# A change to a kernel

A Trainium2 kernel in Tile. Each change is traced through the code before it is run; then its result is given, and at the end why.

## The inputs

From the reference program:

~~~python
D_MODEL = 1024
BATCH = 1
SEQ = 128
DEPTH = 1
DEC_BATCH = 1
DEC_SEQ = 512
PAST_LEN = 256
GRID_W = 64
ML_HEADS = 4
ML_HEAD_DIM = D_MODEL // ML_HEADS
ML_WIDTH = ML_HEADS * ML_HEAD_DIM
DA_HEADS = 8
DA_HEAD_DIM = D_MODEL // (2 * DA_HEADS)
DA_V_DIM = 2 * DA_HEAD_DIM
DA_QK_WIDTH = 2 * DA_HEADS * DA_HEAD_DIM
DA_WIDTH = DA_HEADS * DA_V_DIM
D_FF = 2816
N_MOD = 9
N_GATE_COLS = 4 * ML_HEADS
CHUNK = 128
Q_BLOCK = 128
ROPE_BASE = 10000.0
EPS = 1e-6
IN_SIZES = (ML_WIDTH, ML_WIDTH, ML_WIDTH, ML_WIDTH, N_GATE_COLS,
            DA_QK_WIDTH, DA_QK_WIDTH, DA_WIDTH, D_MODEL, D_MODEL)
D_IN = 4 * ML_WIDTH + N_GATE_COLS + 2 * DA_QK_WIDTH + DA_WIDTH + 2 * D_MODEL
kernel_name = 'diffusion_hybrid_mlstm_diffattn_step'
~~~

The reference program's inputs, by name, type and shape:

~~~text
x_prompt: float32 [1, 128, 1024]
x_sample: float32 [1, 512, 1024]
c: float32 [1, 1024]
cache_k: float32 [1, 1, 256, 8, 2, 64]
cache_v: float32 [1, 1, 256, 8, 128]
state_C: float32 [1, 1, 2, 4, 256, 256]
state_n: float32 [1, 1, 2, 4, 256]
state_m: float32 [1, 1, 2, 4]
c_ctx: float32 [1024]
w_ada: float32 [1, 1024, 9216]
b_ada: float32 [1, 9216]
g_norm: float32 [1, 3, 1024]
ffn1_w1: float32 [1, 1024, 2816]
ffn1_w3: float32 [1, 1024, 2816]
ffn1_w2: float32 [1, 2816, 1024]
ffn2_w1: float32 [1, 1024, 2816]
ffn2_w3: float32 [1, 1024, 2816]
ffn2_w2: float32 [1, 2816, 1024]
w_in: float32 [1, 1024, 9232]
b_gate: float32 [1, 16]
g_qn: float32 [1, 64]
g_kn: float32 [1, 64]
lam_q1: float32 [1, 64]
lam_k1: float32 [1, 64]
lam_q2: float32 [1, 64]
lam_k2: float32 [1, 64]
g_sub: float32 [1, 128]
g_mh: float32 [1, 4, 256]
w_br_m: float32 [1, 1024, 1024]
w_br_d: float32 [1, 1024, 1024]
w_out: float32 [1, 1024, 1024]
~~~

## The kernel

This version passes the check below. Parts that the changes do not touch are left out, as marked.

~~~python
from contextlib import ExitStack, contextmanager
import concourse.bass as bass
import concourse.tile as tile
from concourse import mybir
from concourse._compat import with_exitstack
F32 = mybir.dt.float32
F32R = mybir.dt.float32r
BF16 = mybir.dt.bfloat16
AF = mybir.ActivationFunctionType
ALU = mybir.AluOpType
AX = mybir.AxisListType
PSUM = bass.MemoryType.PSUM
DRAM = bass.MemoryType.DRAM
D = 1024
F = 2816
NS = 512
NP = 128
T = NS + NP
HALF = T // 2
KT = D // 128
# ... lines 21 to 26 left out
def tile_trunk(ctx: ExitStack, tc: tile.TileContext, a: dict):
# ... lines 28 to 42 left out
    def act(*args, **kw):
        return placed(nc.scalar.activation(*args, **kw))
# ... lines 45 to 65 left out
    def natural_log_exp():
        tc.keep_in_program_order(nc.scalar.preload_act_table_set("natural_log_exp_and_others"))
    cp = ctx.enter_context(tc.tile_pool(name="const", bufs=1))
    rawp = ctx.enter_context(tc.tile_pool(name="raw", bufs=2))
    wp = ctx.enter_context(tc.tile_pool(name="wring", bufs=2))
    hp = ctx.enter_context(tc.tile_pool(name="hh", bufs=1))
    dp = ctx.enter_context(tc.tile_pool(name="scratch", bufs=1, space=DRAM))
    in_order = [True]
    def dma(out, in_):
        ins = nc.sync.dma_start(out=out, in_=in_)
        if in_order[0]:
            tc.keep_in_program_order(ins)
        return ins
    def load(pool, shape, src, **kw):
        t = pool.tile(shape, F32, **kw)
        dma(t, src)
        return t
    right = ExitStack()
    ntmp = right.enter_context(tc.tile_pool(name="ntmp", bufs=1, side="right"))
    def residual():
        stack = ExitStack()
        pool = stack.enter_context(tc.tile_pool(name="x1", bufs=1, side="right", reuse_waits="tile"))
# ... lines 88 to 108 left out
    def half(hf):
        return slice(hf * HALF, (hf + 1) * HALF)
    def load_raw(src):
        return load(rawp, [128, 2048], src, tag="raw", name="raw")
    def split_into(h, lo, src, raw=None):
        raw = load_raw(src) if raw is None else raw
# ... lines 115 to 117 left out
    def split_w(src, pool=None, tag="w", raw=None):
# ... lines 119 to 126 left out
    class Banks:
        def __init__(self, pool):
            self.pool, self.order = pool, list(range(8))
        def tile(self, shape, dtype, tag, name):
            i = self.order.pop(0)
            self.order.append(i)
            return self.pool.tile(shape, dtype, tag=f"b{i}", name=name)
# ... lines 134 to 137 left out
    def rstd_of(pool, ss, inv_n, shape, tag, bufs=1, ytag=None, ybufs=1):
# ... lines 139 to 174 left out
    def add_residual(x, ps, d, hf, gate):
        c0 = hf * HALF
        for s0, s1, j in SEGS[hf]:
            ins = stt(x[d][:, s0:s1], ps[:, s0 - c0 : s1 - c0], gate[:, d, j : j + 1], x[d][:, s0:s1], ALU.mult, ALU.add)
# ... lines 179 to 183 left out
    FIRST_GROUPS = ((0, 4), (4, 8), (8, FB))
    def acc_tile(psum):
        return psum.tile([128, 512], F32, tag="mm", name="ps_f")[:, :HALF]
    class Granule:
        def __init__(self, nk, fetch):
            self.nk, self.fetch = nk, fetch
        def load(self):
            self.raw = rawp.tile([128, 2048], F32, tag="raw", name="raw")[:, : 512 * self.nk].rearrange("p (k n) -> p k n", n=256)
            return self.fetch(self.raw)
        def two(self, pool, tag, n, bufs):
            return [pool.tile([128, n], F32R, tag=tag + c, name="w" + tag, bufs=bufs)[:, : n // 4 * self.nk] for c in "HL"]
        def parts(self, fp):
            nk, raw = self.nk, self.raw
            lo, hi = raw[:, :, 0:128], raw[:, :, 128:256]
            B, C = self.two(fp, "B", 1024, 2), self.two(fp, "C", 512, 3)
# ... lines 199 to 217 left out
    class Whole(Granule):
        def split(self, fp=None, t=None):
            flat = self.raw.rearrange("p k n -> p (k n)")
            n = 512 * self.nk
            if t is not None:
                pass
            elif fp is None:
                t = [((0, n, h),) for h in self.two(wp, "w", 2048, None)]
            else:
                B, C = ([fp.tile([128, m], F32R, tag=tag + c, name="w" + tag, bufs=b) for c in "HL"] for tag, m, b in (("B", 1024, 2), ("C", 512, 3)))
                t = [((0, 1024, B[i]), (1024, n, C[i])) for i in range(2)]
            for (c0, c1, lw) in t[1]:
                ((h0, h),) = [(p0, p) for p0, p1, p in t[0] if p0 <= c0 and c1 <= p1]
                h = h[:, c0 - h0 : c1 - h0]
                act(h, flat[:, c0:c1], AF.Copy)
                tt(vec, lw, flat[:, c0:c1], h.bitcast(F32), ALU.subtract)
            self.t = t
# ... lines 235 to 239 left out
    class Winograd:
        def operand_sums(self, pair):
# ... lines 242 to 245 left out
            places = {
# ... lines 247 to 283 left out
        def copy_of(self, p, tag, bufs=1):
# ... lines 285 to 287 left out
        def products(self, work, between, then=(), ahead=None, prepared=False, narrow=0):
# ... lines 289 to 294 left out
            if ahead is not None:
                with tc.issue_after(work[0][0].split_at):
                    work[1][0].parts(self.fp)
                with tc.issue_after(work[1][0].parts_at):
                    ahead()
            for i, (gr, A, done, used) in enumerate(work):
# ... lines 301 to 304 left out
                if i + 2 < n:
                    work[i + 2][0].load()
                elif then:
                    then[i + 2 - n].load()
                if not last and (i > 0 or ahead is None):
                    with tc.issue_after(gr.split_at):
                        work[i + 1][0].parts(self.fp)
# ... lines 312 to 316 left out
                act(Y, X, AF.Copy)
# ... lines 318 to 322 left out
                if not last:
                    work[i + 1][0].sums()
                elif then:
                    then[0].split()
# ... lines 327 to 350 left out
        def add(self, p, u):
            t = self.tmp.tile([128, HALF], F32, tag="nrt", name="t")
            tt(vec, t, p, u, ALU.add)
            return t
    class HalfStep(Winograd):
        def __init__(self, n, fp, tmp, psum, w1, w3, w2, summed):
            self.summed = summed
            self.fp, self.tmp, self.psum, self.w1, self.w3, self.w2 = fp, tmp, psum, w1, w3, w2
            hm = [hp.tile([128, 2, 2, 4, HALF], F32R, tag=t, name="hm") for t in ("hH", "hL")]
            self.part = {(0, 0): hm[0][:, 0], (1, 0): hm[0][:, 1], (1, 1): hm[1][:, 0], (0, 1): hm[1][:, 1]}
            self.g_dram = dp.tile([7, 128, 2, FB, HALF], F32, name=f"g_dram{n}")
            self.up = [
                Granule(4, lambda raw, src=src: dma(raw, src)) for b in range(1, FB) for src in (w1[b], w3[b])
# ... lines 364 to 372 left out
        def begin_gated(self, b):
            self.Q, n = (Q, 8) if b in self.summed else (PLAIN_Q, 4)
            self.SO = self.fp.tile([128, 8, HALF], F32, tag="SO", name="SO")[:, :n]
        def silu_tile(self, f, hf):
            return self.tmp.tile([128, HALF], F32, tag=("nsq", "nt")[f], name="s", bufs=2)
        def gate_plain(self, f, hf, p):
            s = self.silu_tile(f, hf)
            self.at_act = act(s, p[0], AF.Silu)
            tt(vec, self.SO[:, self.Q[f, hf]], p[1], s, ALU.mult)
        def store_g(self, SO, b):
            n = 4
            if b in self.summed:
                self.gated_sums(SO)
                n = 7
            for tag, c0, c1 in (("gA", 0, 4), ("gB", 4, 7)):
# ... lines 388 to 394 stand in the diff
        def gated_sums(self, SO):
            tt(vec, SO[:, S1], SO[:, A21], SO[:, A22], ALU.add)
            tt(vec, SO[:, S3], SO[:, A11], SO[:, A21], ALU.subtract)
            tt(vec, SO[:, S2], SO[:, S1], SO[:, A11], ALU.subtract)
            tt(vec, SO[:, S4], SO[:, A12], SO[:, S2], ALU.subtract)
        def up_done(self, b):
            box = {}
            def of_w1(f, hf, p, u):
                box[f, hf] = s = self.silu_tile(f, hf)
                if u is not None:
                    self.at_vec = tt(vec, s, p, u, ALU.add)
                    p = s
                act(s, p, AF.Silu)
            def of_w3(f, hf, p, u):
                if (f, hf) == (0, 0):
                    self.begin_gated(b)
                    box["SO"] = self.SO
                if u is not None:
                    p = self.add(p, u)
                self.at_vec = tt(vec, box["SO"][:, self.Q[f, hf]], p, box.pop((f, hf)), ALU.mult)
                if len(box) == 1:
                    self.store_g(box["SO"], b)
            return of_w1, of_w3
        def fetch_w2(self, b0, b1, j):
            def f(raw):
                n = b1 - b0
                for h in range(2):
                    ins = dma(raw[:, h * n : (h + 1) * n], self.w2[b0:b1, :, h, 256 * j : 256 * j + 256].rearrange("b p n -> p b n"))
                return ins.ins
# ... lines 424 to 429 left out
        def run_first(self, x, gate, final, between, ahead):
            work, up = self.work, self.ops
            down = {q: [Whole(b1 - b0, self.fetch_w2(b0, b1, j)) for j in range(4)] for q, (b0, b1) in enumerate(FIRST_GROUPS) if q != 1}
            at = [
# ... lines 434 to 437 left out
            def fetch(q, i, eng=nc.gpsimd):
                b0, b1 = FIRST_GROUPS[q]
                eng.dma_start(out=at[q][i][:, :, : b1 - b0].bitcast(F32), in_=self.g_dram[i, :, :, b0:b1, :])
            def moving(q, moves):
                return lambda i: fetch(q, moves[i]) if i in moves else None
            work[-1][3] = moving(0, {S1: 0, S2: 1, A12: 3, S3: 2})
            self.products(work, between, down[0][:2], ahead, prepared=True)
            x = x()
            def unit(q, j, f, hf):
# ... lines 447 to 449 left out
                for kh in range(2):
                    op = at[q][PLAIN_Q[kh, hf]]
                    for b in range(n):
                        w = [down[q][j].w(i, n * kh + b, f) for i in range(2)]
                        mm3(p, *w, op[:, 0, b], op[:, 1, b], kh + b == 0, kh == 1 and b == n - 1)
                self.at_vec = add_residual(x, p, 2 * j + f, hf, gate)
            def seven(j):
                def done(f, hf, p, u):
                    if u is not None:
                        p = self.add(p, u)
                    self.at_vec = add_residual(x, p, 2 * j + f, hf, gate)
                b0, b1 = FIRST_GROUPS[1]
                used = moving(2, {A11: 0, A12: 2, S3: 3} if j == 3 else {})
                return [Granule(b1 - b0, self.fetch_w2(b0, b1, j)), lambda i: at[1][i], done, used]
            mid = [seven(j) for j in range(4)]
            for j in range(4):
                loaded = (down[0][j + 2] if j < 2 else mid[j - 2][0]).load()
                if 0 < j:
# ... lines 468 to 474 stand in the diff
                for hf in range(2):
                    between(len(work) + j, hf)
                    for f in range(2):
                        unit(0, j, f, hf)
                    if (j, hf) == (3, 0):
                        fetch(1, A12)
                        fetch(1, S3)
# ... lines 482 to 488 stand in the diff
            self.products(mid, between_seven, down[2][:2], prepared=True)
            for j in range(4):
# ... lines 491 to 497 stand in the diff
                        unit(2, j, f, hf)
                        final(2 * j + f, hf)
            for j in range(1, 4):
                for f in range(2):
                    unit(2, j, f, 1)
                    final(2 * j + f, 1)
        def run(self, x, gate, final, ahead, aside):
# ... lines 505 to 507 left out
            down = [Whole(n, self.fetch_w2(0, n, j)) for j in range(4)]
            up = self.ops
            at = [[up[i] for i in (A11, S1, S2, A12)], [up[i] for i in (S3, S4, A22)], None]
            def fetch(q, i, eng=nc.sync):
                b0, b1 = ((0, n), *GROUPS)[q]
                eng.dma_start(out=at[q][i][:, :, : b1 - b0].bitcast(F32), in_=self.g_dram[i, :, :, b0:b1, :])
            work = self.up_work()
            work[-1][3] = lambda i: {A11: lambda: fetch(0, 0), S1: lambda: fetch(0, 1), S2: lambda: fetch(0, 2), A12: lambda: fetch(0, 3)}.get(i, nothing)()
            def between(i, at):
                if (i, at) == (0, 1):
                    with tc.issue_after(work[1][0].split_at):
                        aside(i, at)
                else:
                    aside(i, at)
            self.products(work, between, down[:2], ahead)
            at[1] += [self.fp.tile([128, 2, 4, HALF], F32R, tag=tag, name="op") for tag in ("gA", "SO")] + at[0][:2]
            x = x()
            def down_done(q, j):
                def done(f, hf, p, u):
# ... lines 527 to 529 left out
                    add_residual(x, p, d, hf, gate)
# ... lines 531 to 535 left out
                return done, used
            last = [
                [Granule(b1 - b0, self.fetch_w2(b0, b1, j)), lambda i, q=q: at[q][i], *down_done(q, j)]
                for q, (b0, b1) in zip((1, 2), GROUPS) for j in range(4)
            ]
            at[2] = at[0][2:] + at[1][:5]
            moves = {A11: S2, S1: A12, S2: S3, A12: A22, S3: S4}
            for j in range(4):
                ahead = down[j + 2] if j < 2 else last[j - 2][0]
                loaded = ahead.load()
                with tc.issue_after(loaded):
                    for i in ((A11, S1), (S2, A12), (S3,), ())[j]:
                        fetch(1, i)
                if j < 3:
                    down[j + 1].split()
                else:
                    last[0][0].parts(self.fp)
                    last[0][0].sums()
                for hf in range(2):
                    for f in range(2):
                        p = acc_tile(self.psum)
                        for kh in range(2):
                            op = at[0][PLAIN_Q[kh, hf]]
                            for b in range(n):
                                w = [down[j].w(i, n * kh + b, f) for i in range(2)]
                                mm3(p, *w, op[:, 0, b], op[:, 1, b], kh + b == 0, kh == 1 and b == n - 1)
                        add_residual(x, p, 2 * j + f, hf, gate)
# ... lines 563 to 565 left out
            def load_last(load=last[3][0].load):
                with tc.issue_after(load()):
# ... lines 568 to 571 left out
    csil_dram = dp.tile([2, D], F32, name="csil_dram")
# ... lines 573 to 575 left out
    class Columns:
        def __init__(self, n):
            self.todo, self.then, self.next, self.left = list(range(n)), {}, [], [8] * (n // 8)
        def place(self, n, csil, load, ahead=2):
            self.n, self.csil, self.load, self.ahead = n, csil, load, ahead
            self.fetch()
# ... lines 582 to 585 left out
        def tile(self, behind=None):
            self.n -= 1
            n, (raw, junk) = self.todo.pop(0), self.next.pop(0)
            ct = 16 + n
            with ExitStack() as st:
                if behind is not None:
                    st.enter_context(tc.issue_after(behind.ins))
                for v in range(2):
                    placed(vec.tensor_tensor_reduce(
                        out=junk, in0=raw, in1=self.csil[:, v, :], op0=ALU.mult, op1=ALU.add, scale=1.0, scalar=0.0,
                        accum_out=mod[:, ct, v : v + 1],
                    ))
            self.fetch()
            m = n // 8
            self.left[m] -= 1
            if self.left[m] == 0:
                j = slice(16 + 8 * m, 24 + 8 * m)
                tt(vec, mod[:, j, :], mod[:, j, :], b_ada[:, j, None].to_broadcast([128, 8, 2]), ALU.add)
                if m in self.then:
                    self.then[m]()
    x_dram = dp.tile([128, KT, T], F32, name="x_dram")
    hh2 = []
    stats = []
    with ExitStack() as ph:
        fp = ph.enter_context(tc.tile_pool(name="ffn1", bufs=1))
        psum = Banks(ph.enter_context(tc.tile_pool(name="ps1", bufs=1, space=PSUM)))
        small = fp.tile([128, 768], F32, tag="gA", name="small")
# ... lines 613 to 617 left out
        natural_log_exp()
        hs = HalfStep(1, fp, ntmp, psum, a["w1a"], a["w3a"], a["w2a"], range(*FIRST_GROUPS[1]))
        class Opening:
# ... lines 621 to 623 left out
            def load(self, k):
                self.raw[k] = load(fp, [128, 2048], a["w_ada_k"][k], tag=("s1", "s2", "s4", "SO")[k % 4], name="raw_a")
# ... lines 626 to 635 left out
            def squares(self, hf, r):
                p, q = (
                    fp.tile([128, 1024], F32R, tag="B" + c, name="sq", bufs=2)[:, : 2 * HALF].bitcast(F32).rearrange("p (d n) -> p d n", d=2)
# ... lines 639 to 683 left out
            def columns(self, k):
# ... lines 685 to 691 left out
            def norm(self, hf, d):
                c0 = hf * HALF
# ... lines 694 to 703 left out
        raws = [rawp.tile([128, 2048], F32, tag="raw", name="raw") for _ in range(2)]
# ... lines 705 to 716 left out
        def step(ps, k, hf, between=None):
# ... lines 718 to 735 left out
        psum.order = [4, 5, 6]
# ... lines 737 to 760 left out
        psum.order = [0, 1, 2, 3, 4, 5, 6, 7]
        first = acc()
        psum.order = [4, 5, 6]
        for k in range(KT):
            def ahead(k=k):
                if k + 1 < KT:
                    start.columns(k + 1)
# ... lines 768 to 773 left out
                elif k % 2 == 0 and k + 2 < KT:
# ... lines 775 to 796 left out
        hs.work = hs.up_work()
        gated = [hs.work.pop(0)[2] for _ in range(2)]
# ... lines 799 to 802 left out
        psum.order = [4, 5, 6, 7, 0, 1, 2, 3]
        second = acc()
        w1 = [fp.tile([128, n], F32R, tag=tag, name="w" + tag, bufs=bufs) for tag, n, bufs in (("gA", 2048, 1), ("gB", 2048, 1))]
        for k in range(KT):
# ... lines 807 to 811 left out
            if k == 5:
                whole[0].split(t=[((0, 2048, w1[0]),), ((0, 2048, w1[1]),)])
# ... lines 814 to 817 left out
        end, at_act = start.at_vec, hs.at_act
# ... lines 819 to 821 left out
        def whole_units(w, gate, order):
            for f, hf in order:
# ... lines 824 to 826 left out
                gate(f, hf, p, None)
        whole_units(whole[0], gated[0], ((0, 1), (1, 1), (0, 0), (1, 0)))
        with tc.issue_after(end.ins), tc.issue_after(at_act.ins):
            third, fourth = hs.operand_sums(lambda r: x_all[:, 2 * r : 2 * r + 2, :])
        whole[1].split()
        hs.up[3].load()
        hs.store_g(hs.SO, 0)
        whole_units(whole[1], gated[1], ((0, 0), (1, 0), (0, 1), (1, 1)))
        with tc.issue_after(end.ins), tc.issue_after(at_act.ins):
            hs.work[0][0].parts(fp)
            hs.work[0][0].sums()
        columns = Columns(56)
        columns.then = {
# ... lines 840 to 842 left out
        def load_columns(src):
            raw = ada_p[0].tile([128, D], F32, tag="raw", name="raw_a", bufs=2)
            nc.gpsimd.dma_start(out=raw, in_=src)
            return raw, ada_p[1]
        ada = ExitStack()
        ada_p = []
        def begin_columns():
            with tc.issue_after(hs.work[1][0].split_at):
                fourth()
            x_stack.close()
            pool = ada.enter_context(tc.tile_pool(name="ada", bufs=1, side="right", reuse_waits="tile"))
            csil = pool.tile([128, 2, D], F32, name="csil")
            dma(csil, a["c_rows"].partition_broadcast(128))
# ... lines 856 to 871 stand in the diff
                    ada.close()
                    box["x"] = residual()
                    for hf in range(2):
# ... lines 875 to 892 stand in the diff
        def to_mixing(d, hf):
            if not stats:
                stats.extend(Stats(box["l"], h, ntmp) for h in range(2))
            stats[hf].add(d)
            if d % 2:
                dma(x_dram[:, d - 1 : d + 1, half(hf)], box["x"][1][:, d - 1 : d + 1, half(hf)])
            if (d, hf) == (2, 1):
                hh2.extend(hh_tiles(hp))
                norm2(psum, 0)
        def norm2(psum, hf):
            rs = stats[hf].rstd(psum)
            xa, (hH, hL), shift = box["x"][1], hh2, m_of(3)
            for g in range(4):
                xs = xa[:, 2 * g : 2 * g + 2, half(hf)]
                tt(vec, xs, xs, rs[:, None, :].to_broadcast([128, 2, HALF]), ALU.mult)
# ... lines 908 to 915 left out
                ins = tt(vec, hL[:, 2 * g : 2 * g + 2, half(hf)], xs, hH[:, 2 * g : 2 * g + 2, half(hf)].bitcast(F32), ALU.subtract)
            return ins.ins
        class Now:
            def __getitem__(self, d):
                return box["l"][d]
        x = Now()
        hs.run_first(resid, half_m[:, 0], to_mixing, lambda i, at: modulation(i + 2, at), third)
    x_stack = box["x"][0]
# ... lines 924 to 941 left out
    def feat_unit(psum, w, mt, hf, evac, z=None):
        cs = half(hf)
        p = psum.tile([128, 512], F32, tag="mm", name="ps_p")
        p = p[:, :HALF]
# ... lines 946 to 953 left out
    class Fill:
# ... lines 955 to 959 left out
        def granule(self, src, units):
            self.q.append([src, units, None, None])
        def high(self, i):
            if i < len(self.q) and self.q[i][2] is None:
# ... lines 964 to 966 left out
                act(h, raw, AF.Copy)
                self.lows.append(lambda: tt(vec, lo, raw, h.bitcast(F32), ALU.subtract))
                return True
        def low(self):
            if self.lows:
                self.lows.pop(0)()
# ... lines 973 to 1004 left out
        def slot(self, least=1, weight=1.0):
# ... lines 1006 to 1014 left out
    def feat_units(psum, evac, z=None):
# ... lines 1016 to 1036 left out
    psum = att.enter_context(tc.tile_pool(name="ps2", bufs=5, space=PSUM))
# ... lines 1038 to 1040 left out
        raw = load(rawp, [128, KT, 128], a["w_g"], tag="raw", name="wg_raw")
# ... lines 1042 to 1056 left out
        for hf in range(2):
# ... lines 1058 to 1338 left out
    def load_columns_raw(src):
        t = rawp.tile([128, 2048], F32, tag="raw", name="raw_a")
# ... lines 1341 to 1359 left out
    def token(project):
        src, make = project
# ... lines 1362 to 1406 left out
    class Gates(Winograd):
# ... lines 1408 to 1414 left out
        def place_of_fourth(self):
            return self.fp.tile([128, 2, 4, HALF], F32R, tag="s6", name="S")
# ... lines 1417 to 1444 left out
    tok_group(psum, [(w_q, i, e_q) for i in (2, 3, 4)], lambda k: None)
# ... lines 1446 to 1451 left out
    tok_group(psum, [(w_k, i, e_k) for i in (2, 3, 4)], lambda k: None)
    for k in range(KT):
        for hf in range(2):
            gate_step(hf, k)
    G.work[1][0].load()
    def tables():
# ... lines 1458 to 1476 left out
        for nm, g in (("q", g_q), ("k", g_k)):
            A = qk.tile([128, 4, 64], F32, name="ropeA" + nm)
            B = qk.tile([128, 4, 64], F32, name="ropeB" + nm)
# ... lines 1480 to 1485 left out
    rope_p[0] = early.enter_context(tc.tile_pool(name="early", bufs=1, side="right", reuse_waits="tile"))
# ... lines 1487 to 1494 left out
    G.products(G.work, between, narrow=2)
# ... lines 1496 to 1498 left out
    ap = att.enter_context(tc.tile_pool(name="att", bufs=1, reuse_waits="tile"))
# ... lines 1500 to 1514 left out
    def aside(hd, qi, part):
        if hd == 0:
            for _ in range(ROWS.get((qi, part), 0)):
                next(rows, None)
        if part == 0:
            with written():
                fill.low()
        if part == 1 and hd == 1 and qi in (1, 2):
            gate_load(qi - 1)
        if part == 0 and hd == 1 and qi in (2, 3):
            gate_cols()
# ... lines 1526 to 1533 left out
    for hd in range(8):
# ... lines 1535 to 1565 left out
        if hd < 7:
            N = heads[hd + 1]
# ... lines 1568 to 1598 left out
    ada = ExitStack()
    ada_p = ada.enter_context(tc.tile_pool(name="ada2", bufs=1, side="right"))
    mp = ml.enter_context(tc.tile_pool(name="ml", bufs=1, reuse_waits="tile"))
    psum = ml.enter_context(tc.tile_pool(name="ps3", bufs=8, space=PSUM, reuse_waits="tile"))
    mask = load(mp, [128, 2, 128], a["mask"], name="mask")
    fill.pace(1.4, 1)
    class Memory:
        def __init__(self, h):
            self.h = h
        def load(self, fetch=nc.sync.dma_start):
            h = self.h
            self.P = mp.tile([128, 5, 2, 128], F32, tag="P", name="P", bufs=2)
            self.va = mp.tile([128, 5, 258], F32, tag="va", name="va", bufs=2)
            for d in range(2):
                fetch(
                    out=self.P[:, :, d, :], in_=nm_dram[32 * d + h].partition_broadcast(128).rearrange("p (c t) -> p c t", c=5)
                )
            fetch(out=self.va[:, :, 0:256], in_=v_dram[h])
            vec.memset(self.va[:, :, 256:257], 1.0)
            vec.memset(self.va[:, :, 257:258], 0.0)
            for d in range(2):
                tt(vec, self.P[:, :, d, :], self.P[:, :, d, :], mask[:, d, None, :].to_broadcast([128, 5, 128]), ALU.add)
            self.ktok = mp.tile([128, 5, 256], F32, tag="ktok", name="mktok", bufs=2)
            self.hs = mp.tile([128, 5, 256], F32, tag="hs", name="hs", bufs=2)
# ... lines 1623 to 1639 left out
        def cell(self, i, d, accumulate, inter, update):
# ... lines 1641 to 1648 left out
            if inter:
# ... lines 1650 to 1653 left out
                num = mp.tile([128, 258], F32, tag="num", name="num", bufs=3)
                act(num, p2, AF.Copy, scale=cols[:, i, 2, hd : hd + 1])
                tt(vec, num, p1, num, ALU.add)
            if update:
                wv_ = mp.tile([128, 258], F32, tag="wv", name="wv", bufs=2)
                act(wv_, va[:, i, :], AF.Copy, scale=cols[:, i, 1, hd : hd + 1])
                if inter:
                    new = mp.tile([128, 2, 258], F32, tag=f"C{d}", name="C", bufs=2)
                else:
                    new = mp.tile([128, 2, 258], F32, tag="N", name="Cn", bufs=1)
                for dt in range(2):
# ... lines 1665 to 1669 left out
                    else:
                        act(new[:, dt, :], p3, AF.Copy)
# ... lines 1672 to 1675 left out
            den = mp.tile([128, 1], F32, tag="den", name="den", bufs=4)
            ts(den, num[:, 256:257], cols[:, i, 3, hd : hd + 1], ALU.max)
            stt(den, num[:, 256:257], -1.0, den, ALU.mult, ALU.max)
            self.at_vec = vec.reciprocal(den, den)
            if accumulate:
                stt(hs[:, i, :], num[:, 0:256], den, hs[:, i, :], ALU.mult, ALU.add)
            else:
                act(hs[:, i, :], num[:, 0:256], AF.Copy, scale=den)
        def gate(self):
            h = self.h
            self.so = load(mp, [128, 2, T], o_dram[:, 2 * h : 2 * h + 2, :], tag="so", name="so")
            act(self.so, self.so, AF.Ln, bias=1.0)
            act(self.so, self.so, AF.Exp, scale=-1.0)
            self.g = load(mp, [128, 256], a["g_mh"][h].partition_broadcast(128), tag="g_mh", name="g_mh")
        def stats(self):
            ss = mp.tile([128, 5], F32, tag="hss", name="hss")
            for i in range(5):
                junk = mp.tile([128, 256], F32, tag="hjunk", name="hjunk")
                act(junk, self.hs[:, i, :], AF.Square, accum_out=ss[:, i : i + 1])
            self.rs = rstd_of(mp, ss, 1.0 / 256, [128, 5], "hs")
        def finish(self, i):
            hs, so = self.hs, self.so
# ... lines 1698 to 1702 left out
            tt(vec, so[:, :, tok], p[:, 0:256].rearrange("p (a b) -> p a b", a=2), so[:, :, tok], ALU.mult)
            if self.h == 3:
                for dt in range(2):
                    z = zHL[6 + dt]
                    act(z[0][:, tok], so[:, dt, tok], AF.Copy)
                    tt(vec, z[1][:, tok], so[:, dt, tok], z[0][:, tok].bitcast(F32), ALU.subtract)
            elif i == 4:
                nc.sync.dma_start(out=zT_dram[:, 2 * self.h : 2 * self.h + 2, :], in_=so)
    def split_part(src, dst):
        act(dst[:, 0], src, AF.Copy)
        tt(vec, dst[:, 1], src, dst[:, 0].bitcast(F32), ALU.subtract)
        return dst[:, 0], dst[:, 1]
    aHL = []
    def attended():
        k = len(aHL)
        if k % 3 == 0:
            attended.raw = load(rawp, [128, min(3, KT - k), T], aT_dram[:, k : min(k + 3, KT), :], tag="raw", name="a_raw")
        if k < 4:
            t = in_pools["k"].tile([128, 2, T], F32R, tag=f"k{k}", name="aHL")
        else:
            tag = ("ktok", "P", "va", "hs")[k - 4]
            t = mp.tile([128, 2, T], F32R, tag=tag, name="aHL", bufs=2)
        aHL.append(split_part(attended.raw[:, k % 3], t))
    mem = [Memory(h) for h in range(4)]
    in_order[0] = True
    mem[0].load(dma)
    mem[0].load_c()
# ... lines 1730 to 1736 stand in the diff
        mem[0].prep(i)
        fill.slot(0, 0.5)
    for h in range(4):
        m = mem[h]
        later = [[] for _ in range(10)]
        if h < 3:
            mem[h + 1].load()
# ... lines 1744 to 1748 left out
        if h == 3:
            for k in range(KT):
                later[2 + k].append(attended)
        later[9].append(m.gate)
        steps = [(s, 0, s >= 2, True, s < 3) if d == 0 else (3 - s, 1, s >= 2, True, s < 3) for s in range(4) for d in range(2)]
        steps += [(4, d, d == 1, False, True) for d in range(2)]
        for n, (st, then) in enumerate(zip(steps, later)):
            if st[0] == 4 and st[1] == 0 and h < 3:
                mem[h + 1].load_c()
            m.cell(*st)
            if n in ((3, 6, 8), (1, 3, 6, 8), (1, 4, 7), ())[h]:
                columns.tile(m.at_vec)
            for f in then:
                f()
            fill.slot(0)
        m.stats()
    fill.drain()
    y1 = pairs("q", "y1")
    zH, zL = hh_tiles(hp)
    zHL = [(zH[:, k], zL[:, k]) for k in range(KT)]
    sig = [None]
    def gate_of(src, g, mt, hf, **kw):
        if (mt, hf) == (0, 0):
            sig[0] = load(shape=[128, 2, T], src=src[:, 2 * g : 2 * g + 2, :], name="sig", **kw)
            act(sig[0], sig[0], AF.Sigmoid)
        return sig[0][:, mt, half(hf)]
    def d_evac(g):
        def f(p, mt, hf):
            t = gate_of(gd_dram, g, mt, hf, pool=mp, tag=("ktok", "P", "va", "hs")[g], bufs=2)
            tt(vec, y1[g][:, mt, half(hf)], p, t, ALU.mult)
        return f
    for g in range(4):
        fill.granule(a["w_brd"][g], feat_units(psum, d_evac(g), aHL))
    for i in range(5):
        fill.one()
        mem[3].finish(i)
    for k in range(6):
        if k % 3 == 0:
# ... lines 1787 to 1792 stand in the diff
            columns.tile()
    ml.close()
    mix.close()
    psum = Banks(ctx.enter_context(tc.tile_pool(name="ps4", bufs=1, space=PSUM)))
    tmp = ctx.enter_context(tc.tile_pool(name="tmp", bufs=1))
    out = ExitStack()
    zp = out.enter_context(tc.tile_pool(name="yy", bufs=1))
    x_pairs = [pair("k", i, "x") for i in range(2)]
    def load_columns_pair(src):
        raw = pair("k", 2, "raw_a").rearrange("p a t -> p (a t)")[:, :D]
        nc.gpsimd.dma_start(out=raw, in_=src)
        return raw, junk
    junk = pair("k", 3, "junk").rearrange("p a t -> p (a t)")[:, :D]
    columns.place(6, csil2, load_columns_pair, 1)
    with tc.tile_pool(name="gate", bufs=1) as gp:
        yH, yL = hh_tiles(zp)
        yHL = [(yH[:, k], yL[:, k]) for k in range(KT)]
        def m_evac(g):
            def f(p, mt, hf):
                cs = half(hf)
                t = gp.tile([128, HALF], F32, tag="ym", name="ym", bufs=3)
                tt(vec, t, p, gate_of(gm_dram, g, mt, hf, pool=gp, tag="sig", bufs=2), ALU.mult)
                tt(vec, t, t, y1[g][:, mt, cs], ALU.add)
                d = 2 * g + mt
                act(yH[:, d, cs], t, AF.Copy)
                tt(vec, yL[:, d, cs], t, yH[:, d, cs].bitcast(F32), ALU.subtract)
# ... lines 1819 to 1821 left out
        for g in range(2):
            nc.sync.dma_start(out=x_pairs[g], in_=x_dram[:, 2 * g : 2 * g + 2, :])
        while fill.q:
            fill.units(2)
            if columns.n:
                columns.tile()
                if not columns.n:
                    x_pairs += [pair("k", i, "x") for i in range(2, 4)]
                    for g in range(2, 4):
                        nc.sync.dma_start(out=x_pairs[g], in_=x_dram[:, 2 * g : 2 * g + 2, :])
    ada.close()
    x = [x_pairs[d // 2][:, d % 2, :] for d in range(KT)]
    fp = out.enter_context(tc.tile_pool(name="out", bufs=1))
# ... lines 1835 to 1842 left out
    W.append(split_w(a["w_out"][2], fp, "w2"))
    raw = load_raw(a["w_out"][3])
    t = [in_pools["q"].tile([128, 1024], F32R, tag=f"q{i}", name="wo") for i in range(4)]
    for i in range(2):
        r = raw[:, i * 1024 : (i + 1) * 1024]
        act(t[i], r, AF.Copy)
# ... lines 1849 to 1851 left out
    hs = HalfStep(2, None, tmp, psum, a["w1b"], a["w3b"], a["w2b"], range(GROUPS[0][0], FB))
    st = [Stats(x, hf, tmp) for hf in range(2)]
    x2_dram = dp.tile([128, KT, T], F32, name="x2_dram")
    def out_units(hf):
        def evac(p, mt, hf):
            d = 2 * g + mt
            add_residual(x, p, d, hf, m5)
            nc.sync.dma_start(out=x2_dram[:, d, half(hf)], in_=x[d][:, half(hf)])
# ... lines 1860 to 1865 left out
    def normed(hf):
        if hf == 0:
            natural_log_exp()
        rs = st[hf].rstd(psum)
        c0 = hf * HALF
        shift = m_of(6)
        for g in range(4):
            xs = x_pairs[g][:, :, half(hf)]
            tt(vec, xs, xs, rs[:, None, :].to_broadcast([128, 2, HALF]), ALU.mult)
            for d in (2 * g, 2 * g + 1):
                for s0, s1, j in SEGS[hf]:
                    xd, sc, sh = x[d][:, s0:s1], scale[:, 2, d, j : j + 1], shift[:, d, j : j + 1]
                    act(hs.hh(d, hf)[0][:, s0 - c0 : s1 - c0], xd, AF.Identity, scale=sc, bias=sh)
# ... lines 1879 to 1884 left out
    for hf in range(2):
        out_units(hf)
    W = [split_w(src) for src in (a["w1b"][0], a["w3b"][0])]
    out.close()
    queries_of.close()
    hs.fp = ctx.enter_context(tc.tile_pool(name="ffn2", bufs=1, reuse_waits="tile"))
# ... lines 1891 to 1905 left out
                hs.plain(ps[f, i], W[i], f, 1, k)
    for f in range(2):
        hs.gate_plain(f, 1, (ps[f, 0], ps[f, 1]))
    third, fourth = hs.operand_sums(lambda r: x_pairs[r])
    SO = hs.SO
    places = []
    def load_columns_pair(src):
        raw = pair("k", 2, "raw_a").rearrange("p a t -> p (a t)")[:, :D]
        nc.gpsimd.dma_start(out=raw, in_=src)
        return raw, places[2]
    def aside(i, at):
        if (i, at) == (0, 1):
            fourth()
            hs.store_g(SO, 0)
        elif (i, at) == (1, 1):
            places.extend(pair("k", j, n).rearrange("p a t -> p (a t)")[:, :D] for j, n in ((0, "csil"), (1, "csil"), (3, "junk")))
# ... lines 1922 to 1930 stand in the diff
    def residual_pairs():
        x[:] = [x_pairs[d // 2][:, d % 2, :] for d in range(KT)]
        return x
    hs.run(
        residual_pairs, half_m[:, 1], lambda d, hf: nc.sync.dma_start(out=a["y"][:, d, half(hf)], in_=x[d][:, half(hf)]),
        third, aside,
    )
_OUTS = {
    "y": (128, 8, 640), "new_k": (128, 1024), "new_v": (128, 1024),
    "new_c": (2, 4, 128, 2, 258), "new_m": (2, 4, 1),
}
def lay_out(inputs):
# ... lines 1943 to 1946 left out
    def cols(w):
        return w.reshape(8, 128, w.shape[1] // 256, 256).transpose(2, 1, 0, 3)
    def rows(w):
        return w.reshape(w.shape[0] // 256, 2, 128, 1024).transpose(0, 2, 1, 3)
    x = np.concatenate([i["x_sample"][0], i["x_prompt"][0]], 0)
    o["x"] = x.T.reshape(8, 128, 640).transpose(1, 0, 2)
# ... lines 1953 to 1961 left out
    o["b_ada"] = i["b_ada"][0].reshape(72, 128).T
# ... lines 1963 to 1965 left out
    o["w_ada_c"] = wa[:, 2048:].T.reshape(28, 2, 128, 1024).transpose(0, 2, 1, 3)
# ... lines 1967 to 1971 left out
    at = 0
    for n, width in (("mq", 1024), ("mk", 1024), ("mv", 1024), ("mo", 1024), ("g", 16), ("dq", 1024), ("dk", 1024), ("dv", 1024), ("gm", 1024), ("gd", 1024)):
        s = w[:, at : at + width]
        at += width
# ... lines 1976 to 2049 left out
~~~

## The check

Each version is built for the chip and then run in the instruction-level simulator with its race detector on. The run must end, and the outputs must be finite and agree with the reference within bounds. A version can fail by a data race, a semaphore race, a deadlock, NaN or inf, wrong values, a read of memory that it has not written, or a refusal by the build. The simulator fills memory that was never written with NaN and refuses most reads of bytes that still belong to an earlier tile. Tile gives a tile its slot at its first write; tiles of one tag take their slots in the order in which the code first writes them, while other ready work may be reordered; a deadlock over slots is found when the kernel is built. The race detector takes semaphore waits and drains, with what follows from them, as order. Queue order serves between TensorE's matmuls and transposes, except in the row-tile case below; on another engine it does not order a compute instruction's write after an earlier compute instruction's read, whatever the distance. It also counts as data races, when nothing orders them, two engines on one PSUM bank and 32-partition quadrant, reads included; two matmuls from different row tiles of one tiling mode into one bank and quadrant; and two Pool instructions in which different Q7 cores both read or both write the same 16 partitions, the cores being counted from each operand's start partition. A wait on an engine's compute instruction covers its earlier compute instructions. Most reads of SBUF or PSUM bytes last written under another tensor's name are refused, padding included.

## Change 1, to the kernel above

~~~diff
--- before.py
+++ after.py
@@ -388,7 +388,7 @@
                 if c0 < n:
                     g = self.fp.tile([128, 2048 if c0 else 2560], F32R, tag=tag, name="g")
                     g = g[:, : 2 * (c1 - c0) * HALF].rearrange("p (v s n) -> p v s n", v=2, s=c1 - c0)
-                    act(g[:, 0], SO[:, c0:c1], AF.Copy)
+                    self.at_act = act(g[:, 0], SO[:, c0:c1], AF.Copy)
                     tt(vec, g[:, 1], SO[:, c0:c1], g[:, 0].bitcast(F32), ALU.subtract)
                     for i in range(2):
                         nc.sync.dma_start(out=self.g_dram[c0:c1, :, i, b, :].rearrange("s p n -> p s n"), in_=g[:, i].bitcast(F32))
@@ -468,7 +468,8 @@
                     with tc.issue_after(loaded):
                         fetch(1, (A11, S1, S2)[j - 1], nc.sync)
                 if j < 3:
-                    down[0][j + 1].split()
+                    with tc.issue_after(self.at_act.ins):
+                        down[0][j + 1].split()
                 else:
                     mid[0][0].parts(self.fp)
                     mid[0][0].sums()
@@ -482,7 +483,7 @@
             fetch(1, A22)
             fetch(1, S4)
             def between_seven(i, hf):
-                if (i, hf) == (2, 0):
+                if (i, hf) == (3, 0):
                     at[2][1] = self.fp.tile([128, 2, 3, HALF], F32R, tag="gA", name="op")
                     fetch(2, 1)
                 between(len(work) + 4 + i, hf)
@@ -491,7 +492,8 @@
                 if j < 2:
                     down[2][j + 2].load()
                 if j < 3:
-                    down[2][j + 1].split(self.fp if j < 2 else None)
+                    with tc.issue_after(self.at_vec.ins):
+                        down[2][j + 1].split(self.fp if j < 2 else None)
                 for hf in range(1 if j else 2):
                     between(len(work) + 8 + j, hf)
                     for f in range(2):
@@ -856,16 +858,16 @@
             act(csil, csil, AF.Silu)
             nc.sync.dma_start(out=csil_dram, in_=csil[0:1])
             ada_p.extend((pool, pool.tile([128, D], BF16, name="junk")))
-            columns.place(11, csil, load_columns)
+            columns.place(10, csil, load_columns)
         box = {}
         places = []
         def modulation(i, at):
             if i < 20:
                 if (i, at) == (2, 1):
                     begin_columns()
-                if at and (3 <= i < 18 and not (6 <= i < 14 and i % 2)):
+                if (i, at) == (16, 0) or at and i in (3, 4, 5, 7, 9, 11, 14, 15, 16):
                     columns.tile(hs.at_vec)
-                elif at and i == 18:
+                elif at and i == 17:
                     csil = fp.tile([128, 2, D], F32, tag="gB", name="csil")
                     places.append(csil)
                     dma(csil, csil_dram.partition_broadcast(128))
@@ -875,18 +877,19 @@
                         dma(box["x"][1][:, :, half(hf)], a["x"][:, :, half(hf)])
             elif at or i < 24:
                 if (i, at) == (20, 0):
-                    natural_log_exp()
+                    with tc.issue_after(hs.at_act.ins):
+                        natural_log_exp()
                     g = fp.tile([128, 2 * 4 * HALF], F32, tag="SO", name="ada")
-                    raws = [g[:, i * D : (i + 1) * D] for i in range(2)]
+                    raws = [t[:, i * D : (i + 1) * D] for t in (g, fp.tile([128, 2 * 4 * HALF], F32, tag="gA", name="ada")) for i in range(2)]
                     junk = g[:, 2 * D :].bitcast(BF16)
                     def load_columns(src):
                         raws.append(raws.pop(0))
                         nc.gpsimd.dma_start(out=raws[0], in_=src)
                         return raws[0], junk
-                    columns.place(13, places[0], load_columns)
+                    columns.place(14, places[0], load_columns, 4)
                 for _ in range(TILES.get((i, at), 0)):
                     columns.tile(hs.at_vec)
-        TILES = {(20, 1): 1, (21, 0): 1, (21, 1): 2, (22, 0): 1, (22, 1): 2, (23, 0): 1, (23, 1): 1, (24, 1): 1, (25, 1): 1, (26, 1): 1, (28, 1): 1}
+        TILES = {(20, 1): 1, (21, 0): 1, (21, 1): 2, (22, 0): 1, (22, 1): 2, (23, 0): 2, (23, 1): 1, (24, 1): 1, (25, 1): 1, (26, 1): 1, (27, 0): 1}
         def resid():
             box["l"] = [box["x"][1][:, d, :] for d in range(KT)]
             return box["l"]
@@ -1730,7 +1733,7 @@
     csil2 = ada_p.tile([128, 2, D], F32, name="csil")
     dma(csil2, csil_dram.partition_broadcast(128))
     in_order[0] = False
-    columns.place(18, csil2, load_columns_raw, 1)
+    columns.place(10, csil2, load_columns_raw, 1)
     with written():
         fill.units(2)
     for i in range(5):
@@ -1787,6 +1790,12 @@
             raw = load(rawp, [128, 3, T], zT_dram[:, k : k + 3, :], tag="raw", name="z_raw")
         act(zH[:, k], raw[:, k % 3], AF.Copy)
         tt(vec, zL[:, k], raw[:, k % 3], zH[:, k].bitcast(F32), ALU.subtract)
+    def load_columns_so(src):
+        t = mp.tile([128, 2, T], F32, tag="so", name="raw_a").rearrange("p a t -> p (a t)")[:, :D]
+        nc.gpsimd.dma_start(out=t, in_=src)
+        return t, junk
+    junk = mp.tile([128, 2, 258], F32, tag="N", name="junk", bufs=1).rearrange("p a n -> p (a n)")[:, : D // 2].bitcast(BF16)
+    columns.place(8, csil2, load_columns_so, 1)
     while fill.q:
         fill.one()
         if columns.n:
@@ -1922,9 +1931,9 @@
             for v in range(2):
                 nc.sync.dma_start(out=places[v], in_=csil_dram[v].partition_broadcast(128))
             columns.place(8, Two(places[:2]), load_columns_pair, 1)
-        elif at and 3 <= i < 3 + 15 and i % 2 == 1:
+        elif (i, at) == (16, 0) or at and 3 <= i < 16 and i % 2 == 1:
             columns.tile(hs.at_vec)
-        elif (i, at) == (18, 1):
+        elif (i, at) == (17, 1):
             x_pairs[:] = pairs("k", "x")
             for g in range(4):
                 nc.sync.dma_start(out=x_pairs[g], in_=x2_dram[:, 2 * g : 2 * g + 2, :])
~~~

### Trace

1. The hunks in order.
 - `store_g`: keeps the last ScalarE copy into `g[:, 0]` as `self.at_act`.
 - `run_first`, first down group: `down[0][j + 1].split()` is queued behind `self.at_act`.
 - `between_seven`: the new `gA` tile `at[2][1]` and `fetch(2, 1)` move from (2, 0) to (3, 0).
 - Last down group: the split is queued behind `self.at_vec`.
 - `begin_columns`: 10 columns instead of 11. `modulation` calls `columns.tile` at a new list of places, and the csil reload moves from 18 to 17.
 - At (20, 0): raws grow to four 1024-column slots, two in the `SO` tile and two in a new `gA` tile. `place(14, ..., 4)` replaces 13, and `TILES` changes.
 - csil2 phase: 18 becomes 10. A new `place(8, ...)` uses mp tags `so` and `N`.
 - Second half step: tiles fall at 3, 5, ..., 15 and (16, 0), and the pairs reload at (17, 1).

2. Do the NoSync edges close a loop? `self.at_act` is last set in the `store_g` calls of the up stage, before the down loop. `self.at_vec` is set by `seven` and `unit` before each later split. Each edge points backwards in program order on its own engine: the ScalarE copies of a split behind a ScalarE copy, and the VectorE subtractions behind a VectorE add. `hs.at_act` also exists before (20, 0). Nothing in this step points forward.

3. Is the column total right? Before: 11 + 13 + 18 + 6 + 8 = 56. After: 10 + 14 + 10 + 8 + 6 + 8 = 56, the argument of `Columns(56)`. The planned total agrees, so the calls that consume each phase have to be counted.

4. Phase one, 10 columns. The calls at `at` = 1 are i = 3, 4, 5, 7, 9, 11, 14, 15, 16, which makes nine. With (16, 0) there are ten. The reload at (17, 1) comes after them, so `ada.close()` follows the last reader. The old list was 3, 4, 5, 6, 8, 10, 12, 14, 15, 16, 17, eleven calls, which confirms one truthy `at` per index.

5. What indices does `modulation` see later? FB is 2816 / 256 = 11. `hs.up` has 20 granules and two entries are popped, so `len(work)` is 18. The lambda adds 2. The first down loop gives 20..23, `between_seven` gives 18 + 4 + i + 2 = 24..27, and the last loop gives 28 and up. This matches the (20, 0) branch being the start of the first down loop.

6. Phase two, 14 columns. `TILES` sums to 1 + 1 + 2 + 1 + 2 + 2 + 1 + 1 + 1 + 1 + 1 = 14. Its last entry is `(27, 0): 1`. Is that entry reached? `between_seven(3, 0)` calls `between(25, 0)`, which calls `modulation(27, 0)`. The first test, `i < 20`, is false. The second is `elif at or i < 24:`, that is `0 or 27 < 24`, false. The body holding `for _ in range(TILES.get((i, at), 0))` is not entered. The old table had only `at` = 1 entries from 24 on, all of which passed this guard. So 13 columns are consumed and one remains in both `columns.n` and `self.next`.

7. Which bytes does the leftover hold? `load_columns` rotates four entries and fills `raws[0]`: load 1 takes slot 1, load 2 slot 2, load 3 slot 3, load 4 slot 0, and load k takes slot k mod 4. Load 14 takes slot 2, the first half of the `gA` tile. Its junk lies in the `SO` tile. With `ahead` 4 it was already fetched some tiles earlier. The body of `fetch` is left out, but `tile` always pops `self.next` from the front, and `place` as printed does not empty it.

8. Who reads it? The next consumer is the csil2 phase: `columns.place(10, csil2, load_columns_raw, 1)` sets `n` to 10, and the first `columns.tile(m.at_vec)` at h = 0, n = 3 pops the old pair. It reads the first half step's `gA` tile and writes junk in its `SO` tile, long after `ph` closed the pool `ffn1`. `tc.issue_after(behind.ins)` places that reduce behind a cell of the memory phase, so it cannot move forward.

9. What does that do to the slot? `fp` is `ffn1` with `bufs=1`, so tag `gA` has one slot. At (3, 0) the code requests a new `gA` tile and `fetch(2, 1)` writes it. The slot comes only when the earlier tile is released, and the release depends on all accessors, among them the reduce of step 8. That reduce stands behind `m.at_vec`, which needs the projections and so the residual stored by `to_mixing`. That residual needs `unit(2, ...)`, which multiplies by the operands in `at[2]`; `at[2][1]` is one of them. The chain is: fetch(2, 1) waits for the release, the release for the late reduce, and the late reduce for the units that need fetch(2, 1). That is a cycle over a slot.

10. Correction to weigh: the late use also lies outside an open pool, and the printed lines do not show whether the builder rejects this on its own or the slot wait is what stops it. Also, one column would stay in `todo` at the end, so `left[6]` would stop at 1 and the last group would never receive its `b_ada` addition.

11. Had (27, 0) run, would the order inside `between_seven` matter? The new `gA` tile is requested and fetched before `columns.tile`, but that reduce needs only loaded data and `hs.at_vec`, so the fetch would merely wait. That is no fault by itself.

12. The other places. The four raw slots have 1024 fp32 each. `gA` is asked for as 2 * 4 * 320 = 2560 fp32, equal to the 2560 of `store_g`. The `gA` tile at (20, 0) comes after the last `store_g`. The new `so` tile of [128, 2, 640] is cut to 1024 columns. `N` holds 516 fp32, and junk takes 512 of them as 1024 BF16. `so` is last read by `mem[3].finish(4)`, written before it in the code. The BF16 reduce output matches the form already used. The load is a plain gpsimd DMA into SBUF. In the second half step, i = 3, 5, 7, 9, 11, 13, 15 makes seven tiles and (16, 0) the eighth, before (17, 1), and the guard there admits (16, 0).

13. Weighing. The skipped (27, 0) tile is certain on every schedule, because it is decided while the code is traced. Its first consequence is an old `gA` tile held by a reader far downstream while the same single slot is required upstream. The forecast is a deadlock found at build. Next in likelihood come a read of bytes of another tile and a builder refusal of the late use.

Verdict before the run: it deadlocks (chance of passing: 5 in 100).

### Result

The version deadlocked.

~~~text
DeadlockException: Deadlock detected!
Tile op_4036 (needed by I-4037, InstDMACopy from kernel.py::440) is waiting for a slot of tag 'gA' of pool 'ffn1' (bufs=1); all of that tag's slots are held by ada_3197.
Tile raw_4658 (needed by I-4659, InstDMACopy from kernel.py::75) is waiting for a slot of tag 'raw' (without tag= or offset=, a tile's tag is its name) of pool 'raw' (bufs=2); all of that tag's slots are held by raw_4178, raw_4283.
If the tiles on a line above must be live at the same time, raise bufs= for their tag or give some of them another tag.
  line 2056, in kernel: build(nc, {k: v.shape for k, v in o.items()})
  line 2041, in build: with tile.TileContext(nc, schedule_with_timeline_sim=True) as tc:
~~~

## Trying a fix

Steps 6 to 9 found it: ada_3197 is the `gA` raw tile kept by the column left at `(27, 0)`, and op_4036 is `at[2][1]`, which `fetch(2, 1)` writes. A repair must consume the fourteenth column where the guard admits it, preferably before that request: `(26, 1)`.

~~~diff
--- before.py
+++ after.py
@@ -890,5 +890,5 @@
                 for _ in range(TILES.get((i, at), 0)):
                     columns.tile(hs.at_vec)
-        TILES = {(20, 1): 1, (21, 0): 1, (21, 1): 2, (22, 0): 1, (22, 1): 2, (23, 0): 2, (23, 1): 1, (24, 1): 1, (25, 1): 1, (26, 1): 1, (27, 0): 1}
+        TILES = {(20, 1): 1, (21, 0): 1, (21, 1): 2, (22, 0): 1, (22, 1): 2, (23, 0): 2, (23, 1): 1, (24, 1): 1, (25, 1): 1, (26, 1): 2}
         def resid():
             box["l"] = [box["x"][1][:, d, :] for d in range(KT)]
~~~

The table still sums to 14, and every key now passes `elif at or i < 24:`. Both last columns are reduced at `between_seven(2, 1)`, before the `gA` request at (3, 0), so its release waits for nothing downstream. The wait for tag `raw` likely follows from the same stall. No space is added. The risk is a second fault hidden in the new `so` and `N` places or behind the left-out callbacks of `columns.then`; it looks small. Chance of passing: 88 in 100.

The patched version passed the check.

The run bears out the cause: with `(26, 1): 2` the build ends and the check passes, though the patched version was not run on a chip. The patch cures the fault for the check. It gives up the separate place at `(27, 0)`, so two columns share `(26, 1)`. Widening the guard to admit `(27, 0)` is another place to mend, not run. No hunk was tested alone.

## Why change 1 failed

A table entry counts only if the guard in front of the lookup lets its key through, and a tile's slot comes free only when its last accessor has run. The guard stands in the code, and the slot rule is Tile's. The pool's `bufs=1` gives the tag one slot, as the message confirms. Before the change every key from 24 on had `at` = 1, and the raw slots lay only in the `SO` tile, so no column load held `gA`.

On a chip. The build stops while the instructions are being ordered, so no program exists and nothing reaches a chip.

The trace in hindsight. The forecast was right, for the real cause. Step 6 decided it: it ran `modulation(27, 0)` through both guards and counted 13 of 14. Steps 7 to 9 gave the held tile, which the message names, and the late reader and the cycle, which it does not show. Steps 5, 7 and 9 lean on left-out bodies (`up_work`, `fetch`, the projections); the message's named tiles support the held slot and the waiting fetch, while the late reader and the rest of the cycle are read from the code. The result settles step 10's doubt: the slot wait stops the build. Its second consequence, a column left in `todo` and group 6 without `b_ada`, was never reached. In the patched version the 10 and the 14 columns of the first half step are all consumed, and the planned total stays 56. Step 11 remains not run, since the patched version has no entry at `(27, 0)`.

To carry over. When a schedule table of calls is edited, pass every key through the guards in front of the lookup and count the calls against the number placed. Then check which ring slot the last loads occupy and whether any of their readers depends on the next tile of that tag. A reader that stands later in the code but depends neither on that tile nor on work queued behind its first write only delays it.
